# A change to a kernel

A Trainium2 kernel in Tile. Each change is traced through the code before it is run; then its result is given, and at the end why.

## The inputs

From the reference program:

~~~python
D_MODEL = 2048
BATCH = 1
SEQ = 256
DEPTH = 1
CHUNK = 64
D_MIX = D_MODEL
D_ATTN = D_MIX // 2
D_POOL = D_MIX - D_ATTN
HEAD_DIM = 128
N_HEADS = D_ATTN // HEAD_DIM
POOL_WINDOWS = (2, 4, 8, 16)
N_POOL_GROUPS = len(POOL_WINDOWS)
POOL_GROUP_DIM = D_POOL // N_POOL_GROUPS
D_FF = ((8 * D_MODEL // 3 + 127) // 128) * 128
Q_BLOCK = 128
N_MOD = 9
D_IN_PROJ = 3 * D_ATTN + N_HEADS + D_POOL
EPS = 1e-6
kernel_name = "hybrid_fox_pool_macaron_block"
_drawn_inputs = setup_inputs
def setup_inputs(seed: int = 0) -> dict:
    key = jax.random.key(seed)
    ks = jax.random.split(key, 20)
    L = DEPTH
    return {
        "x": _nrm(ks[0], (BATCH, SEQ, D_MODEL), 1.0),
        "c": _nrm(ks[1], (BATCH, D_MODEL), 1.0),
        "w_ada": _nrm(ks[2], (L, D_MODEL, N_MOD * D_MODEL), 0.5 * D_MODEL ** -0.5),
        "b_ada": _nrm(ks[3], (L, N_MOD * D_MODEL), 0.02),
        "ffn1_norm_g": 1.0 + _nrm(ks[4], (L, D_MODEL), 0.05),
        "ffn1_w_in": _nrm(ks[5], (L, D_MODEL, 2 * D_FF), D_MODEL ** -0.5),
        "ffn1_w_out": _nrm(ks[6], (L, D_FF, D_MODEL), D_FF ** -0.5),
        "mix_norm_g": 1.0 + _nrm(ks[7], (L, D_MODEL), 0.05),
        "w_in": _nrm(ks[8], (L, D_MODEL, D_IN_PROJ), D_MODEL ** -0.5),
        "b_forget": jax.random.uniform(ks[9], (L, N_HEADS), jnp.float32, 1.0, 4.0),
        "q_norm_g": 1.0 + _nrm(ks[10], (L, HEAD_DIM), 0.05),
        "k_norm_g": 1.0 + _nrm(ks[11], (L, HEAD_DIM), 0.05),
        "pool_w": _nrm(ks[12], (L, N_POOL_GROUPS, POOL_GROUP_DIM, POOL_GROUP_DIM), POOL_GROUP_DIM ** -0.5),
        "pool_scale": 1.0 + _nrm(ks[13], (L, D_POOL), 0.1),
        "w_out": _nrm(ks[14], (L, D_MIX, D_MODEL), D_MIX ** -0.5),
        "ffn2_norm_g": 1.0 + _nrm(ks[15], (L, D_MODEL), 0.05),
        "ffn2_w_in": _nrm(ks[16], (L, D_MODEL, 2 * D_FF), D_MODEL ** -0.5),
        "ffn2_w_out": _nrm(ks[17], (L, D_FF, D_MODEL), D_FF ** -0.5),
        "final_norm_g": 1.0 + _nrm(ks[18], (D_MODEL,), 0.05),
    }
def setup_inputs(seed=0):
    import zlib
    import numpy as np
    out = dict(_drawn_inputs(seed))
    spreads = {}
    factors = {'b_ada': 2.884,
     'ffn1_norm_g': 7.48,
     'mix_norm_g': 5.109,
     'q_norm_g': 8.0,
     'k_norm_g': 8.0,
     'pool_scale': 2.864,
     'ffn2_norm_g': 7.303}
    for name, (base, spread) in spreads.items():
        noise = np.random.default_rng([zlib.crc32(name.encode()), seed]).standard_normal(out[name].shape)
        drawn = base * np.exp(spread * noise) if base else spread * noise
        out[name] = __import__('jax').numpy.asarray(drawn.astype(out[name].dtype))
    for name, factor in factors.items():
        out[name] = (out[name] * factor).astype(out[name].dtype)
    return out
~~~

## The kernel

This version passes the check below.

~~~python
from contextlib import ExitStack
import numpy as np
import concourse.bass as bass
import concourse.tile as tile
from concourse import mybir
from concourse._compat import with_exitstack
from concourse.masks import make_identity
F32 = mybir.dt.float32
F32R = mybir.dt.float32r
AF = mybir.ActivationFunctionType
ALU = mybir.AluOpType
AX = mybir.AxisListType
P = 128
SEQ = 256
D = 2048
KD = D // P
FF = 5504
KF = FF // P
NH = 8
HD = 128
UT = 16
RAW, NCH, WB = 4, 2, 4
UN = UT * P
BLOCKS1 = (
    (range(0, 24), range(0, 1), 1.34),
    (range(0, 24), range(1, 3), 0.75),
    (range(24, KF), range(0, 3), 0.75),
    (range(KF), range(3, 8), 0.7),
    (range(KF), range(8, KD), 0.6),
)
BLOCKS2 = ((range(KF), range(0, 8), 0.5), (range(KF), range(8, KD), 0.5))
GROUP = 3
WINDOWS = (2, 4, 8, 16)
EPS = 1e-6
NEG = -3.0e38
QSCALE = float(HD) ** -0.5
PAD = 16
SH1, SC1, G1, SH2, SC2, G2, SH3, SC3, G3 = range(9)
V_ADA = 0
V_N1, V_N2, V_N3, V_NF = 144, 160, 176, 192
V_PS = 208
V_Q, V_K = 216, 217
V_BF = 218
V_END = 226
def ffn_in_plan(blocks):
    for pairs, ks, rate in blocks:
        n = GROUP if ks[0] == 0 else 1
        yield pairs[:n], ks, rate
        for j in pairs[n:]:
            yield (j,), ks, rate
def group_order(pairs, ks):
    if len(pairs) > 1:
        return [(k, j, half) for k in ks for j in pairs for half in range(2)]
    return [(k, j, half) for j in pairs for half in range(2) for k in ks]
def ffn_in_order(blocks):
    for pairs, ks, _ in ffn_in_plan(blocks):
        for k, j, half in group_order(pairs, ks):
            yield k, half * KF + j
def ffn_out_order():
    for d in range(KD):
        for k in range(KF):
            yield k, d
def mixer_qkv_order():
    for base in (8, 0, 16):
        for c in range(2):
            for k in range(KD):
                for i in range(4):
                    yield k, base + 4 * c + i
def mixer_u_order():
    for j in range(8):
        for k in range(KD):
            yield k, 24 + j
def pool_order():
    for g in range(4):
        for dt in range(2):
            for ct in range(2):
                yield 2 * g + ct, dt
def wout_order():
    for d in range(KD):
        for k in range(KD):
            yield k, d
@with_exitstack
def block_kernel(ctx, tc, xT, cvec, wada, wts, wf, vecs, out):
    nc = tc.nc
    const = ctx.enter_context(tc.tile_pool(name="const", bufs=1))
    big = ctx.enter_context(tc.tile_pool(name="big", bufs=1))
    wpool = ctx.enter_context(tc.tile_pool(name="wpool", bufs=1))
    work = ctx.enter_context(tc.tile_pool(name="work", bufs=2))
    psum = ctx.enter_context(tc.tile_pool(name="psum", bufs=4, space=bass.MemoryType.PSUM))
    def mm_tile():
        return psum.tile([P, 512], F32, tag="mm", name="mm", bufs=4)
    def sm_tile():
        return psum.tile([P, 512], F32, tag="sm", name="sm", bufs=4)
    def pair_tile(shape, dt, name):
        return big.tile(shape, dt, tag="pair", name=name, bufs=44)
    crow1 = [pair_tile([1, 512], F32, f"crow1{i}") for i in range(4)]
    for i in range(4):
        nc.sync.dma_start(out=crow1[i], in_=cvec[:, i * 512 : (i + 1) * 512])
    x = [const.tile([P, SEQ], F32, name=f"x{d}") for d in range(KD)]
    for d in range(KD):
        nc.sync.dma_start(out=x[d], in_=xT[:, d, :])
    vec = const.tile([P, V_END], F32, name="vec")
    nc.sync.dma_start(out=vec, in_=vecs)
    ones = const.tile([P, P], F32, name="ones")
    nc.vector.memset(ones, 1.0)
    mean_w = const.tile([P, 1], F32, name="mean_w")
    nc.vector.memset(mean_w, 1.0 / D)
    ident = const.tile([P, P], F32, name="ident")
    make_identity(nc, ident)
    eps_t = const.tile([P, 1], F32, name="eps_t")
    nc.vector.memset(eps_t, EPS)
    crow = const.tile([P, D], F32, name="crow")
    for i in range(4):
        pt = mm_tile()
        nc.tensor.matmul(pt, lhsT=ones[:1, :], rhs=crow1[i], start=True, stop=True)
        nc.scalar.activation(crow[:, i * 512 : (i + 1) * 512], pt, AF.Silu)
    mod = [const.tile([P, KD], F32, name=f"mod{s}") for s in range(9)]
    def ada(section, t):
        r = wpool.tile([P, D], F32, tag="raw", name="ada", bufs=RAW)
        nc.sync.dma_start(out=r, in_=wada[section * KD + t])
        def product():
            nc.vector.scalar_tensor_tensor(
                out=r, in0=r, scalar=1.0, in1=crow, op0=ALU.mult, op1=ALU.mult,
                accum_out=mod[section][:, t : t + 1],
            )
        return product
    def bias_ada(s):
        return vec[:, V_ADA + s * KD : V_ADA + (s + 1) * KD]
    todo = []
    state = {"unit": 0, "at": UT, "h": None, "l": None, "rate": 0.0, "credit": 0.0}
    def plan_sections(*sections):
        todo.extend((s, t, None) for s in sections for t in range(KD))
    begun = []
    def load_one():
        s, t, then = todo.pop(0)
        begun.append((s, t, ada(s, t), then))
    def end_begun():
        while begun:
            _, _, product, then = begun.pop(0)
            product()
            if then:
                then()
    def finish(section, tile_=None):
        while any(p[0] == section and (tile_ is None or p[1] == tile_) for p in todo):
            load_one()
        if any(p[0] == section and (tile_ is None or p[1] == tile_) for p in begun):
            end_begun()
    def split(dst_h, dst_l, src):
        nc.scalar.copy(out=dst_h, in_=src)
        nc.vector.tensor_sub(out=dst_l, in0=src, in1=dst_h.bitcast(F32))
    CH = UN // NCH
    def load_unit():
        raw = wpool.tile([P, UN], F32, tag="raw", name="raw", bufs=RAW)
        nc.sync.dma_start(out=raw, in_=wts[state["unit"]])
        state["h"], state["l"] = [], []
        for i in range(NCH):
            wh = wpool.tile([P, CH], F32R, tag="wh", name="wh", bufs=WB)
            wl = wpool.tile([P, CH], F32R, tag="wl", name="wl", bufs=WB)
            split(wh, wl, raw[:, i * CH : (i + 1) * CH])
            state["h"].append(wh)
            state["l"].append(wl)
        state["unit"] += 1
        state["at"] = 0
        end_begun()
        state["credit"] += state["rate"]
        while state["credit"] >= 1.0:
            state["credit"] -= 1.0
            if todo:
                load_one()
    def next_tiles(n=1):
        if state["at"] == UT:
            load_unit()
        a = state["at"]
        state["at"] += n
        i, o = divmod(a * P, CH)
        return state["h"][i][:, o : o + n * P], state["l"][i][:, o : o + n * P]
    def mm3(out_ap, hk, start, stop, shared=False):
        wh, wl = next_tiles()
        nc.tensor.matmul(out_ap, lhsT=wh, rhs=hk[:, 0, :], start=start, stop=False, skip_group_check=shared)
        nc.tensor.matmul(out_ap, lhsT=wh, rhs=hk[:, 1, :], start=False, stop=False, skip_group_check=shared)
        nc.tensor.matmul(out_ap, lhsT=wl, rhs=hk[:, 0, :], start=False, stop=stop, skip_group_check=shared)
    def rsqrt_cols(v, n, eps):
        s = work.tile([P, n], F32, tag="rs_s", name="rs_s")
        nc.scalar.activation(s, v, AF.Sqrt, bias=eps_t)
        ve = work.tile([P, n], F32, tag="rs_v", name="rs_v")
        nc.vector.tensor_scalar_add(out=ve, in0=v, scalar1=EPS)
        r0 = work.tile([P, n], F32, tag="rs_r0", name="rs_r0")
        nc.vector.reciprocal(out=r0, in_=s)
        t = work.tile([P, n], F32, tag="rs_t", name="rs_t")
        nc.vector.tensor_mul(out=t, in0=r0, in1=ve)
        nc.vector.scalar_tensor_tensor(out=t, in0=t, scalar=-0.5, in1=r0, op0=ALU.mult, op1=ALU.mult)
        r = work.tile([P, n], F32, tag="rs_r", name="rs_r")
        nc.vector.scalar_tensor_tensor(out=r, in0=t, scalar=1.5, in1=r0, op0=ALU.add, op1=ALU.mult)
        return r
    class Stats:
        def __init__(self):
            self.acc = None
        def add(self, d):
            sq = work.tile([P, SEQ], F32, tag="hu", name="sq", bufs=2)
            nc.scalar.activation(sq, x[d], AF.Square)
            if d == KD - 1:
                self.last = sq
            elif self.acc is None:
                self.acc = work.tile([P, SEQ], F32, tag="acc", name="acc", bufs=1)
                nc.vector.tensor_copy(out=self.acc, in_=sq)
            else:
                nc.vector.tensor_add(out=self.acc, in0=self.acc, in1=sq)
        def rms_row(self):
            st = sm_tile()
            for i, part in enumerate((self.acc, self.last)):
                for tt in range(2):
                    nc.tensor.matmul(
                        st[:, tt : tt + 1], lhsT=part[:, tt * P : (tt + 1) * P], rhs=mean_w,
                        start=i == 0 and tt == 0, stop=i == 1, skip_group_check=True,
                    )
            r = rsqrt_cols(st[:, 0:2], 2, EPS)
            rb = sm_tile()
            for tt in range(2):
                diag = work.tile([P, P], F32, tag="diag", name="diag")
                nc.vector.tensor_scalar_mul(out=diag, in0=ident, scalar1=r[:, tt : tt + 1])
                nc.tensor.matmul(rb[:, tt * P : (tt + 1) * P], lhsT=ones, rhs=diag, start=True, stop=True)
            rs = work.tile([P, SEQ], F32, tag="rrow", name="rrow", bufs=1)
            nc.scalar.copy(out=rs, in_=rb[:, :SEQ])
            return rs
    def make_h(d, rrow, a_col, b_col):
        u = work.tile([P, SEQ], F32, tag="hu", name="hu", bufs=2)
        nc.vector.scalar_tensor_tensor(out=u, in0=x[d], scalar=a_col, in1=rrow, op0=ALU.mult, op1=ALU.mult)
        h = big.tile([P, 2, SEQ], F32R, tag="h", name="h", bufs=16)
        nc.scalar.activation(h[:, 0, :], u, AF.Identity, bias=b_col)
        nc.vector.scalar_tensor_tensor(
            out=h[:, 1, :], in0=u, scalar=b_col, in1=h[:, 0, :].bitcast(F32), op0=ALU.add, op1=ALU.subtract
        )
        return h
    scales = {s: const.tile([P, KD], F32, name=f"a{s}") for s in (SC1, SC2, SC3)}
    shifts = {s: const.tile([P, KD], F32, name=f"b{s}") for s in (SC1, SC2, SC3)}
    def scale_shift(s_sc, s_sh, v_norm, c):
        a, b = scales[s_sc][:, c], shifts[s_sc][:, c]
        g = vec[:, v_norm : v_norm + KD][:, c]
        nc.vector.tensor_add(out=a, in0=mod[s_sc][:, c], in1=bias_ada(s_sc)[:, c])
        nc.vector.scalar_tensor_tensor(out=a, in0=a, scalar=1.0, in1=g, op0=ALU.add, op1=ALU.mult)
        nc.vector.tensor_add(out=b, in0=mod[s_sh][:, c], in1=bias_ada(s_sh)[:, c])
    def gate(s, factor):
        finish(s)
        g = const.tile([P, KD], F32, name=f"g{s}")
        nc.vector.tensor_add(out=g, in0=mod[s], in1=bias_ada(s))
        if factor != 1.0:
            nc.vector.tensor_scalar_mul(out=g, in0=g, scalar1=factor)
        return g
    def swiglu(ab, j):
        s = work.tile([P, SEQ], F32, tag="silu", name="silu")
        nc.scalar.activation(s, ab[:, :SEQ], AF.Silu)
        gf = work.tile([P, SEQ], F32, tag="hu", name="gf")
        nc.vector.tensor_mul(out=gf, in0=ab[:, SEQ:512], in1=s)
        gj = pair_tile([P, 2, SEQ], F32R, f"g{j}")
        split(gj[:, 0, :], gj[:, 1, :], gf)
        if j == KF - 1:
            warm = work.tile([P, 1], F32, tag="warm", name="warm")
            nc.scalar.activation(warm, s[:, :1], AF.Square)
            nc.scalar.activation(warm, warm, AF.Sqrt)
        return gj
    def ffn_in(h_of, blocks):
        spill, g = {}, [None] * KF
        for pairs, ks, rate in ffn_in_plan(blocks):
            state["rate"] = rate
            pts = {j: mm_tile() for j in pairs}
            many = len(pairs) > 1
            for k, j, half in group_order(pairs, ks):
                first = k == ks[0]
                mm3(
                    pts[j][:, half * SEQ : (half + 1) * SEQ], h_of(k),
                    first and not (many and half), k == ks[-1], shared=many,
                )
            for j in pairs:
                if ks[0] == 0:
                    spill[j] = pair_tile([P, 512], F32, f"spill{j}")
                    nc.scalar.copy(out=spill[j], in_=pts[j])
                    continue
                nc.vector.tensor_add(out=spill[j], in0=pts[j], in1=spill[j])
                if ks[-1] == KD - 1:
                    g[j] = swiglu(spill[j], j)
        return g
    def residual_out(ks, gate_t, after=None):
        st = Stats()
        for d in range(KD):
            pt = mm_tile()
            for k in range(len(ks)):
                mm3(pt[:, :SEQ], ks[k], k == 0, k == len(ks) - 1)
            nc.vector.scalar_tensor_tensor(
                out=x[d], in0=pt[:, :SEQ], scalar=gate_t[:, d : d + 1], in1=x[d], op0=ALU.mult, op1=ALU.add
            )
            st.add(d)
            if after:
                after(d)
        return st
    def modulated(s_sc, s_sh, v_norm, rrow_of):
        made = {}
        def make(k):
            if k not in made:
                c = slice(k, k + 1)
                scale_shift(s_sc, s_sh, v_norm, c)
                made[k] = make_h(k, rrow_of(), scales[s_sc][:, c], shifts[s_sc][:, c])
        def h_of(k):
            if k not in made:
                finish(s_sc, k)
                finish(s_sh, k)
                make(k)
            return made[k]
        return make, h_of
    st = Stats()
    for d in range(KD):
        st.add(d)
    rrow1 = st.rms_row()
    make1, h1_of = modulated(SC1, SH1, V_N1, lambda: rrow1)
    for k in range(KD):
        todo.append((SC1, k, None))
        todo.append((SH1, k, (lambda k=k: make1(k))))
    plan_sections(G1, SC2, SH2, G2)
    for k in range(KD):
        todo.append((SC3, k, None))
        todo.append((SH3, k, None))
    plan_sections(G3)
    g = ffn_in(h1_of, BLOCKS1)
    gate1 = gate(G1, 0.5)
    state["rate"] = 0.62
    st = residual_out(g, gate1)
    mask = pair_tile([P, 384], F32, "mask")
    nc.gpsimd.memset(mask, 0.0)
    for o in (0, 256):
        nc.gpsimd.affine_select(
            out=mask[:, o : o + P], in_=mask[:, o : o + P], compare_op=ALU.is_ge, fill=NEG,
            base=0, pattern=[[-1, P]], channel_multiplier=1,
        )
    tri = pair_tile([P, SEQ], F32, "tri")
    nc.gpsimd.memset(tri, 1.0)
    nc.gpsimd.affine_select(
        out=tri[:, :P], in_=tri[:, :P], compare_op=ALU.is_ge, fill=0.0,
        base=0, pattern=[[1, P]], channel_multiplier=-1,
    )
    sels = [pair_tile([NH, 4, P], F32, f"sel{i}") for i in range(2)]
    sel = [sels[h // 4][:, h % 4, :] for h in range(NH)]
    for h in range(NH):
        nc.vector.tensor_copy(out=sel[h], in_=ident[:NH, h : h + 1].to_broadcast([NH, P]))
    invs = [pair_tile([P, 2, SEQ], F32, f"inv{i}") for i in range(2)]
    inv = [invs[i // 2][:, i % 2, :] for i in range(4)]
    for i, w in enumerate(WINDOWS):
        nc.gpsimd.memset(inv[i], 1.0 / w)
        for t in range(w - 1):
            nc.gpsimd.memset(inv[i][:, t : t + 1], 1.0 / (t + 1))
    state["rate"] = 0.47
    finish(SC2)
    finish(SH2)
    scale_shift(SC2, SH2, V_N2, slice(0, KD))
    rrow2 = st.rms_row()
    h2 = [make_h(d, rrow2, scales[SC2][:, d : d + 1], shifts[SC2][:, d : d + 1]) for d in range(KD)]
    wfr = pair_tile([P, KD, NH], F32, "wfr")
    nc.sync.dma_start(out=wfr, in_=wf)
    wfh = pair_tile([P, KD, NH], F32R, "wfh")
    wfl = pair_tile([P, KD, NH], F32R, "wfl")
    split(wfh, wfl, wfr)
    fcol = pair_tile([P, 2, NH], F32, "fcol")
    frow = pair_tile([NH, SEQ], F32, "frow")
    nlf = work.tile([P, 2, NH], F32, tag="nlf", name="nlf", bufs=1)
    def forget_logits():
        zf = work.tile([P, 2, NH], F32, tag="zf", name="zf", bufs=1)
        fp = sm_tile()
        for tt in range(2):
            ts_ = slice(tt * P, (tt + 1) * P)
            o = fp[:, tt * NH : (tt + 1) * NH]
            for k in range(KD):
                nc.tensor.matmul(o, lhsT=h2[k][:, 0, ts_], rhs=wfh[:, k, :], start=k == 0, stop=False)
                nc.tensor.matmul(o, lhsT=h2[k][:, 1, ts_], rhs=wfh[:, k, :], start=False, stop=False)
                nc.tensor.matmul(o, lhsT=h2[k][:, 0, ts_], rhs=wfl[:, k, :], start=False, stop=k == KD - 1)
        for tt in range(2):
            nc.vector.tensor_add(
                out=zf[:, tt, :], in0=fp[:, tt * NH : (tt + 1) * NH], in1=vec[:, V_BF : V_BF + NH]
            )
        ez = work.tile([P, 2, NH], F32, tag="ez", name="ez", bufs=1)
        nc.scalar.activation(ez, zf, AF.Abs)
        nc.scalar.activation(ez, ez, AF.Exp, scale=-1.0)
        nc.scalar.activation(ez, ez, AF.Ln, bias=1.0)
        nc.vector.scalar_tensor_tensor(out=nlf, in0=zf, scalar=0.0, in1=ez, op0=ALU.min, op1=ALU.subtract)
        nc.vector.tensor_scalar_mul(out=nlf, in0=nlf, scalar1=-1.0)
    def forget_columns():
        fcp = sm_tile()
        nc.tensor.matmul(fcp[:, 0:NH], lhsT=tri[:, :P], rhs=nlf[:, 0, :], start=True, stop=True)
        nc.tensor.matmul(fcp[:, NH : 2 * NH], lhsT=ones, rhs=nlf[:, 0, :], start=True, stop=False)
        nc.tensor.matmul(fcp[:, NH : 2 * NH], lhsT=tri[:, :P], rhs=nlf[:, 1, :], start=False, stop=True)
        nc.vector.tensor_copy(out=fcol, in_=fcp[:, : 2 * NH].rearrange("p (a b) -> p a b", a=2))
    def forget_rows():
        frp = sm_tile()
        for tt in range(2):
            nc.tensor.matmul(
                frp[:NH, tt * P : (tt + 1) * P], lhsT=fcol[:, tt, :], rhs=ident, start=True, stop=True
            )
        nc.vector.tensor_copy(out=frow, in_=frp[:NH, :SEQ])
    def project(c):
        pts = [mm_tile() for _ in range(2)]
        for k in range(KD):
            wh, wl = next_tiles(4)
            for tt in range(2):
                hh, hl = (h2[k][:, i, tt * P : (tt + 1) * P] for i in range(2))
                nc.tensor.matmul(pts[tt], lhsT=hh, rhs=wh, start=k == 0, stop=False)
                nc.tensor.matmul(pts[tt], lhsT=hh, rhs=wl, start=False, stop=False)
                nc.tensor.matmul(pts[tt], lhsT=hl, rhs=wh, start=False, stop=k == KD - 1)
        return pts
    def norm_heads(pts, name):
        qr = [pair_tile([P, 4, HD], F32, f"qr{name}{tt}") for tt in range(2)]
        ss = work.tile([P, 8], F32, tag="ss", name="ss")
        for tt in range(2):
            nc.scalar.copy(out=qr[tt], in_=pts[tt].rearrange("p (a b) -> p a b", a=4))
            for i in range(4):
                junk = work.tile([P, HD], F32, tag="diag", name="junk")
                nc.scalar.activation(
                    junk, qr[tt][:, i, :], AF.Square, accum_out=ss[:, tt * 4 + i : tt * 4 + i + 1]
                )
        vq = work.tile([P, 8], F32, tag="vq", name="vq")
        nc.vector.tensor_scalar_mul(out=vq, in0=ss, scalar1=1.0 / HD)
        r = rsqrt_cols(vq, 8, EPS)
        for tt in range(2):
            for i in range(4):
                nc.scalar.activation(
                    qr[tt][:, i, :], qr[tt][:, i, :], AF.Copy, scale=r[:, tt * 4 + i : tt * 4 + i + 1]
                )
        return qr
    def turn_heads(qr, v_col, name):
        halves = [pair_tile([P, 2, SEQ], F32, f"qt{name}{i}") for i in range(2)]
        for tt in range(2):
            tp = sm_tile()
            for i in range(4):
                nc.tensor.transpose(tp[:, i * P : (i + 1) * P], qr[tt][:, i, :], ident)
            for i in range(2):
                nc.scalar.activation(
                    halves[i][:, :, tt * P : (tt + 1) * P],
                    tp[:, i * 2 * P : (i + 1) * 2 * P].rearrange("p (a b) -> p a b", a=2),
                    AF.Copy, scale=vec[:, v_col : v_col + 1],
                )
        return [halves[i][:, j, :] for i in range(2) for j in range(2)]
    def keep_values(pts, c):
        for tt in range(2):
            v = pair_tile([P, 512], F32, f"v{c}{tt}")
            nc.scalar.copy(out=v, in_=pts[tt])
            values.append(v)
    values, kT, qT = [], [], []
    k0 = norm_heads(project(0), "k0")
    forget_logits()
    k1 = norm_heads(project(1), "k1")
    kT += turn_heads(k0, V_K, "k0")
    forget_columns()
    q0 = norm_heads(project(0), "q0")
    kT += turn_heads(k1, V_K, "k1")
    forget_rows()
    q1 = norm_heads(project(1), "q1")
    qT += turn_heads(q0, V_Q, "q0")
    keep_values(project(0), 0)
    qT += turn_heads(q1, V_Q, "q1")
    keep_values(project(1), 1)
    mix = [None] * 16
    probs, turned = {}, {}
    parts = (slice(0, P), slice(P, 384))
    def attend1(h):
        fb = sm_tile()
        nc.tensor.matmul(fb[:, :SEQ], lhsT=sel[h], rhs=frow, start=True, stop=True)
        lg = sm_tile()
        nc.tensor.matmul(lg[:, :P], lhsT=qT[h][:, :P], rhs=kT[h][:, :P], start=True, stop=True)
        nc.tensor.matmul(lg[:, P:384], lhsT=qT[h][:, P:], rhs=kT[h], start=True, stop=True)
        dec = pair_tile([P, 384], F32, f"dec{h}")
        nc.vector.scalar_tensor_tensor(
            out=dec[:, :P], in0=fb[:, :P], scalar=fcol[:, 0, h : h + 1], in1=mask[:, :P],
            op0=ALU.subtract, op1=ALU.add,
        )
        nc.vector.scalar_tensor_tensor(
            out=dec[:, P:384], in0=fb[:, :SEQ], scalar=fcol[:, 1, h : h + 1], in1=mask[:, P:384],
            op0=ALU.subtract, op1=ALU.add,
        )
        lo = pair_tile([P, 384], F32, f"lo{h}")
        nc.vector.scalar_tensor_tensor(
            out=lo, in0=lg[:, :384], scalar=QSCALE, in1=dec, op0=ALU.mult, op1=ALU.add
        )
        mx = work.tile([P, 2], F32, tag="mx", name="mx")
        sums = work.tile([P, 2], F32, tag="sums", name="sums")
        for tt in range(2):
            nc.vector.reduce_max(out=mx[:, tt : tt + 1], in_=lo[:, parts[tt]], axis=AX.X)
        nc.vector.tensor_scalar_mul(out=mx, in0=mx, scalar1=-1.0)
        for tt in range(2):
            nc.scalar.activation(
                lo[:, parts[tt]], lo[:, parts[tt]], AF.Exp, bias=mx[:, tt : tt + 1],
                accum_out=sums[:, tt : tt + 1],
            )
        rs = work.tile([P, 2], F32, tag="rs", name="rs")
        nc.vector.reciprocal(out=rs, in_=sums)
        for tt in range(2):
            nc.scalar.activation(lo[:, parts[tt]], lo[:, parts[tt]], AF.Copy, scale=rs[:, tt : tt + 1])
        probs[h] = lo
    def attend2(h):
        tp = sm_tile()
        for i in range(3):
            nc.tensor.transpose(tp[:, i * P : (i + 1) * P], probs[h][:, i * P : (i + 1) * P], ident)
        turned[h] = pair_tile([P, 384], F32, f"pT{h}")
        nc.scalar.copy(out=turned[h], in_=tp[:, :384])
    def attend3(h):
        c, o = divmod(h, 4)
        hs = slice(o * HD, (o + 1) * HD)
        pT = turned[h]
        av = sm_tile()
        nc.tensor.matmul(av[:, :SEQ], lhsT=values[2 * c][:, hs], rhs=pT[:, :SEQ], start=True, stop=False)
        nc.tensor.matmul(av[:, P:SEQ], lhsT=values[2 * c + 1][:, hs], rhs=pT[:, SEQ:384], start=False, stop=True)
        mix[h] = pair_tile([P, 2, SEQ], F32R, f"mix{h}")
        nc.scalar.copy(out=mix[h][:, 0, :], in_=av[:, :SEQ])
        nc.vector.tensor_sub(out=mix[h][:, 1, :], in0=av[:, :SEQ], in1=mix[h][:, 0, :].bitcast(F32))
    pooled = {}
    def pool_tile(j):
        pt = mm_tile()
        for k in range(KD):
            mm3(pt[:, :SEQ], h2[k], k == 0, k == KD - 1)
        gi = j // 2
        u = pair_tile([P, PAD + SEQ], F32, f"u{j}")
        nc.gpsimd.memset(u[:, :PAD], 0.0)
        nc.scalar.copy(out=u[:, PAD:], in_=pt[:, :SEQ])
        cur, n, w, at = u, PAD + SEQ, 1, 0
        while w < WINDOWS[gi]:
            nxt = pair_tile([P, PAD + SEQ], F32, f"win{j}{w}")
            nc.vector.tensor_add(out=nxt[:, at + w : n], in0=cur[:, at + w : n], in1=cur[:, at : n - w])
            at += w
            cur, w = nxt, 2 * w
        pm = pair_tile([P, SEQ], F32, f"pm{j}")
        nc.vector.tensor_mul(out=pm, in0=cur[:, PAD:], in1=inv[gi])
        nc.vector.tensor_sub(out=pm, in0=pm, in1=u[:, PAD:])
        pooled[j] = pair_tile([P, 2, SEQ], F32R, f"pool{j}")
        split(pooled[j][:, 0, :], pooled[j][:, 1, :], pm)
    def pool_map(gi):
        for dt in range(2):
            pt = mm_tile()
            for ct in range(2):
                mm3(pt[:, :SEQ], pooled[2 * gi + ct], ct == 0, ct == 1)
            j = 2 * gi + dt
            ps = vec[:, V_PS + j : V_PS + j + 1]
            m = pair_tile([P, 2, SEQ], F32R, f"mix{8 + j}")
            nc.scalar.activation(m[:, 0, :], pt[:, :SEQ], AF.Copy, scale=ps)
            nc.vector.scalar_tensor_tensor(
                out=m[:, 1, :], in0=pt[:, :SEQ], scalar=ps, in1=m[:, 0, :].bitcast(F32),
                op0=ALU.mult, op1=ALU.subtract,
            )
            mix[8 + j] = m
    begin = ((0,), (1, 2), (3,), (4, 5), (6,), (7,), (), ())
    for j in range(8):
        pool_tile(j)
        for h in begin[j]:
            attend1(h)
        for h in begin[j - 1] if j >= 1 else ():
            attend2(h)
        for h in begin[j - 2] if j >= 2 else ():
            attend3(h)
    for gi in range(4):
        pool_map(gi)
    gate2 = gate(G2, 1.0)
    warm = work.tile([P, 1], F32, tag="warm", name="warm")
    nc.scalar.activation(warm, probs[7][:, :1], AF.Square)
    nc.scalar.activation(warm, warm, AF.Sqrt)
    st = residual_out(mix, gate2)
    while todo and not (todo[0][0] == SC3 and todo[0][1] >= len(BLOCKS2[0][1])):
        load_one()
    end_begun()
    rrow3 = st.rms_row()
    make3, h3_of = modulated(SC3, SH3, V_N3, lambda: rrow3)
    for k in range(len(BLOCKS2[0][1])):
        make3(k)
    todo[:] = [(s, t, (lambda k=t: make3(k)) if s == SH3 else then) for s, t, then in todo]
    g = ffn_in(h3_of, BLOCKS2)
    gate3 = gate(G3, 0.5)
    ys = [pair_tile([P, 2, SEQ], F32, f"y{i}") for i in range(KD // 2)]
    def scaled(d):
        nc.scalar.activation(ys[d // 2][:, d % 2, :], x[d], AF.Copy, scale=vec[:, V_NF + d : V_NF + d + 1])
    st = residual_out(g, gate3, scaled)
    rrow4 = st.rms_row()
    for i in range(KD // 2):
        nc.vector.tensor_mul(
            out=ys[i], in0=ys[i], in1=rrow4.rearrange("p (a b) -> p a b", a=1).to_broadcast([P, 2, SEQ])
        )
        nc.sync.dma_start(out=out[:, 2 * i : 2 * i + 2, :], in_=ys[i])
def _tiles(w, order):
    kt, ct = w.shape[0] // P, w.shape[1] // P
    t = w.reshape(kt, P, ct, P)
    ks, cs = (np.array(i) for i in zip(*order))
    picked = t[ks, :, cs, :]
    n = len(ks) // UT
    return picked.reshape(n, UT, P, P).transpose(0, 2, 1, 3).reshape(n, P, UN)
def _cols(v):
    return np.ascontiguousarray(v.reshape(-1, P).T)
def kernel(**inputs):
    import concourse.bacc as bacc
    from concourse.bass_utils import run_bass_kernel_spmd
    a = {k: np.asarray(v) for k, v in inputs.items()}
    w_in = a["w_in"][0]
    w_qkvu = np.concatenate([w_in[:, :3072], w_in[:, 3080:]], axis=1)
    ffn1_in, ffn1_out = a["ffn1_w_in"][0], a["ffn1_w_out"][0]
    ffn2_in, ffn2_out = a["ffn2_w_in"][0], a["ffn2_w_out"][0]
    wts = np.concatenate(
        [
            _tiles(ffn1_in, ffn_in_order(BLOCKS1)),
            _tiles(ffn1_out, ffn_out_order()),
            _tiles(w_qkvu, list(mixer_qkv_order()) + list(mixer_u_order())),
            _tiles(a["pool_w"][0].reshape(1024, 256), pool_order()),
            _tiles(a["w_out"][0], wout_order()),
            _tiles(ffn2_in, ffn_in_order(BLOCKS2)),
            _tiles(ffn2_out, ffn_out_order()),
        ],
        axis=0,
    )
    wada = np.ascontiguousarray(a["w_ada"][0].T).reshape(144, P, D)
    wf = np.ascontiguousarray(w_in[:, 3072:3080].reshape(KD, P, NH).transpose(1, 0, 2))
    vecs = np.concatenate(
        [
            _cols(a["b_ada"][0]),
            _cols(a["ffn1_norm_g"][0]),
            _cols(a["mix_norm_g"][0]),
            _cols(a["ffn2_norm_g"][0]),
            _cols(a["final_norm_g"]),
            _cols(a["pool_scale"][0]),
            _cols(a["q_norm_g"][0]),
            _cols(a["k_norm_g"][0]),
            np.broadcast_to(a["b_forget"][0], (P, NH)),
        ],
        axis=1,
    )
    xT = np.ascontiguousarray(a["x"][0].T.reshape(KD, P, SEQ).transpose(1, 0, 2))
    arrays = {
        "xT": xT, "cvec": a["c"], "wada": wada, "wts": wts, "wf": wf,
        "vecs": np.ascontiguousarray(vecs),
    }
    nc = bacc.Bacc("TRN2", target_bir_lowering=False, num_devices=1, dynamic_dma_scratch_size=1024)
    args = [
        nc.dram_tensor(f"in_{n}", v.shape, mybir.dt.from_np(v.dtype), kind="ExternalInput").ap()
        for n, v in arrays.items()
    ]
    o = nc.dram_tensor("out_0", (P, KD, SEQ), F32, kind="ExternalOutput").ap()
    with tile.TileContext(nc, schedule_with_timeline_sim=True) as tc:
        block_kernel(tc, *args, o)
    r = run_bass_kernel_spmd(nc, [{f"in_{n}": v for n, v in arrays.items()}], core_ids=[0])
    got = r.results[0]["out_0"]
    return np.ascontiguousarray(got.transpose(1, 0, 2).reshape(D, SEQ).T)[None]
~~~

## The check

Each version is built for the chip and then run in the instruction-level simulator with its race detector on. The run must end, and the outputs must be finite and agree with the reference within bounds. A version can fail by a data race, a semaphore race, a deadlock, NaN or inf, wrong values, a read of memory that it has not written, or a refusal by the build. The simulator fills memory that was never written with NaN and refuses most reads of bytes that still belong to an earlier tile. Tile gives a tile its slot at its first write; tiles of one tag take their slots in the order in which the code first writes them, while other ready work may be reordered; a deadlock over slots is found when the kernel is built.

## Change 1, to the kernel above

~~~diff
--- before.py
+++ after.py
@@ -18,18 +18,14 @@
 KF = FF // P
 NH = 8
 HD = 128
-UT = 16
-RAW, NCH, WB = 4, 2, 4
+UT = 8
 UN = UT * P
-BLOCKS1 = (
-    (range(0, 24), range(0, 1), 1.34),
-    (range(0, 24), range(1, 3), 0.75),
-    (range(24, KF), range(0, 3), 0.75),
-    (range(KF), range(3, 8), 0.7),
-    (range(KF), range(8, KD), 0.6),
-)
-BLOCKS2 = ((range(KF), range(0, 8), 0.5), (range(KF), range(8, KD), 0.5))
+AHEAD, RAW, RADA = 3, 4, 2
 GROUP = 3
+TILE_PAIR = 0.655
+FAST, SLOW = 0.39, 0.2
+WAVE1 = (1, 13.5, 6.0)
+WAVE2 = (8, 13.5, 6.0)
 WINDOWS = (2, 4, 8, 16)
 EPS = 1e-6
 NEG = -3.0e38
@@ -42,18 +38,25 @@
 V_Q, V_K = 216, 217
 V_BF = 218
 V_END = 226
-def ffn_in_plan(blocks):
-    for pairs, ks, rate in blocks:
-        n = GROUP if ks[0] == 0 else 1
-        yield pairs[:n], ks, rate
-        for j in pairs[n:]:
-            yield (j,), ks, rate
+def ffn_in_plan(wave, group):
+    first, step, delay = wave
+    done, now = [0] * KF, 0.0
+    while min(done) < KD:
+        j = 0
+        while j < KF:
+            ready = min(KD, first + max(0, int((now - delay) / step)))
+            n = group if now == 0.0 else 1
+            if done[j] < ready:
+                yield range(j, j + n), range(done[j], ready)
+                now += n * TILE_PAIR * (ready - done[j])
+                done[j : j + n] = [ready] * n
+            j += n
 def group_order(pairs, ks):
     if len(pairs) > 1:
         return [(k, j, half) for k in ks for j in pairs for half in range(2)]
     return [(k, j, half) for j in pairs for half in range(2) for k in ks]
-def ffn_in_order(blocks):
-    for pairs, ks, _ in ffn_in_plan(blocks):
+def ffn_in_order(wave, group):
+    for pairs, ks in ffn_in_plan(wave, group):
         for k, j, half in group_order(pairs, ks):
             yield k, half * KF + j
 def ffn_out_order():
@@ -93,12 +96,12 @@
         return psum.tile([P, 512], F32, tag="sm", name="sm", bufs=4)
     def pair_tile(shape, dt, name):
         return big.tile(shape, dt, tag="pair", name=name, bufs=44)
-    crow1 = [pair_tile([1, 512], F32, f"crow1{i}") for i in range(4)]
+    crow1 = wpool.tile([1, D], F32, tag="ada", name="crow1", bufs=RADA)
+    nc.sync.dma_start(out=crow1, in_=cvec)
+    xs = [const.tile([P, 4, SEQ], F32, name=f"x{i}") for i in range(4)]
     for i in range(4):
-        nc.sync.dma_start(out=crow1[i], in_=cvec[:, i * 512 : (i + 1) * 512])
-    x = [const.tile([P, SEQ], F32, name=f"x{d}") for d in range(KD)]
-    for d in range(KD):
-        nc.sync.dma_start(out=x[d], in_=xT[:, d, :])
+        nc.sync.dma_start(out=xs[i], in_=xT[:, 4 * i : 4 * i + 4, :])
+    x = [xs[d // 4][:, d % 4, :] for d in range(KD)]
     vec = const.tile([P, V_END], F32, name="vec")
     nc.sync.dma_start(out=vec, in_=vecs)
     ones = const.tile([P, P], F32, name="ones")
@@ -109,14 +112,10 @@
     make_identity(nc, ident)
     eps_t = const.tile([P, 1], F32, name="eps_t")
     nc.vector.memset(eps_t, EPS)
+    mod = [const.tile([P, KD], F32, name=f"mod{s}") for s in range(9)]
     crow = const.tile([P, D], F32, name="crow")
-    for i in range(4):
-        pt = mm_tile()
-        nc.tensor.matmul(pt, lhsT=ones[:1, :], rhs=crow1[i], start=True, stop=True)
-        nc.scalar.activation(crow[:, i * 512 : (i + 1) * 512], pt, AF.Silu)
-    mod = [const.tile([P, KD], F32, name=f"mod{s}") for s in range(9)]
     def ada(section, t):
-        r = wpool.tile([P, D], F32, tag="raw", name="ada", bufs=RAW)
+        r = wpool.tile([P, D], F32, tag="ada", name="ada", bufs=RADA)
         nc.sync.dma_start(out=r, in_=wada[section * KD + t])
         def product():
             nc.vector.scalar_tensor_tensor(
@@ -127,53 +126,78 @@
     def bias_ada(s):
         return vec[:, V_ADA + s * KD : V_ADA + (s + 1) * KD]
     todo = []
-    state = {"unit": 0, "at": UT, "h": None, "l": None, "rate": 0.0, "credit": 0.0}
+    begun = []
+    chains = []
+    state = {"loaded": 0, "split": 0, "at": UT, "piece": -1, "cur": None, "credit": 0.0}
+    ready = []
     def plan_sections(*sections):
         todo.extend((s, t, None) for s in sections for t in range(KD))
-    begun = []
     def load_one():
         s, t, then = todo.pop(0)
-        begun.append((s, t, ada(s, t), then))
-    def end_begun():
-        while begun:
-            _, _, product, then = begun.pop(0)
-            product()
-            if then:
-                then()
+        begun.append((s, t, state["piece"], ada(s, t), then))
+    def end_one():
+        _, _, _, product, then = begun.pop(0)
+        product()
+        if then:
+            then()
+    def later(*steps):
+        chains.append(list(steps))
+    def step_chains(most=None):
+        if most is None:
+            for c in chains:
+                c.pop(0)()
+            chains[:] = [c for c in chains if c]
+        else:
+            while len(chains) > most:
+                for f in chains.pop(0):
+                    f()
+    def wanted(p, section, tile_):
+        return p[0] == section and (tile_ is None or p[1] == tile_)
     def finish(section, tile_=None):
-        while any(p[0] == section and (tile_ is None or p[1] == tile_) for p in todo):
+        while any(wanted(p, section, tile_) for p in todo):
+            if len(begun) == RADA:
+                end_one()
             load_one()
-        if any(p[0] == section and (tile_ is None or p[1] == tile_) for p in begun):
-            end_begun()
+        while any(wanted(p, section, tile_) for p in begun):
+            end_one()
     def split(dst_h, dst_l, src):
         nc.scalar.copy(out=dst_h, in_=src)
         nc.vector.tensor_sub(out=dst_l, in0=src, in1=dst_h.bitcast(F32))
-    CH = UN // NCH
-    def load_unit():
-        raw = wpool.tile([P, UN], F32, tag="raw", name="raw", bufs=RAW)
-        nc.sync.dma_start(out=raw, in_=wts[state["unit"]])
-        state["h"], state["l"] = [], []
-        for i in range(NCH):
-            wh = wpool.tile([P, CH], F32R, tag="wh", name="wh", bufs=WB)
-            wl = wpool.tile([P, CH], F32R, tag="wl", name="wl", bufs=WB)
-            split(wh, wl, raw[:, i * CH : (i + 1) * CH])
-            state["h"].append(wh)
-            state["l"].append(wl)
-        state["unit"] += 1
+    raws = []
+    def load_piece():
+        if state["loaded"] < wts.shape[0]:
+            raw = wpool.tile([P, UN], F32, tag="raw", name="raw", bufs=RAW)
+            nc.sync.dma_start(out=raw, in_=wts[state["loaded"]])
+            raws.append(raw)
+            state["loaded"] += 1
+    def split_piece():
+        if raws:
+            raw = raws.pop(0)
+            wh = wpool.tile([P, UN], F32R, tag="wh", name="wh", bufs=AHEAD + 1)
+            wl = wpool.tile([P, UN], F32R, tag="wl", name="wl", bufs=AHEAD + 1)
+            split(wh, wl, raw)
+            ready.append((wh, wl))
+    def next_piece():
+        state["piece"] += 1
+        state["cur"] = ready.pop(0)
         state["at"] = 0
-        end_begun()
-        state["credit"] += state["rate"]
-        while state["credit"] >= 1.0:
+        split_piece()
+        load_piece()
+        state["credit"] += FAST if todo and todo[0][0] in (SC1, SH1, SC3, SH3) else SLOW_OF[0]
+        if state["credit"] >= 1.0 and todo and len(begun) < RADA:
             state["credit"] -= 1.0
-            if todo:
-                load_one()
+            load_one()
+        state["credit"] = min(state["credit"], 2.0)
+        step_chains()
+        if begun and state["piece"] - begun[0][2] >= AHEAD + 1:
+            end_one()
+    SLOW_OF = [SLOW]
     def next_tiles(n=1):
         if state["at"] == UT:
-            load_unit()
+            next_piece()
         a = state["at"]
         state["at"] += n
-        i, o = divmod(a * P, CH)
-        return state["h"][i][:, o : o + n * P], state["l"][i][:, o : o + n * P]
+        return tuple(w[:, a * P : (a + n) * P] for w in state["cur"])
     def mm3(out_ap, hk, start, stop, shared=False):
         wh, wl = next_tiles()
         nc.tensor.matmul(out_ap, lhsT=wh, rhs=hk[:, 0, :], start=start, stop=False, skip_group_check=shared)
@@ -195,23 +219,26 @@
     class Stats:
         def __init__(self):
             self.acc = None
+            self.parts = None
         def add(self, d):
-            sq = work.tile([P, SEQ], F32, tag="hu", name="sq", bufs=2)
+            sq = work.tile([P, SEQ], F32, tag="act", name="sq", bufs=2)
             nc.scalar.activation(sq, x[d], AF.Square)
             if d == KD - 1:
                 self.last = sq
+                step_chains(0)
             elif self.acc is None:
-                self.acc = work.tile([P, SEQ], F32, tag="acc", name="acc", bufs=1)
+                self.acc = work.tile([P, SEQ], F32, tag="gf", name="acc", bufs=2)
                 nc.vector.tensor_copy(out=self.acc, in_=sq)
             else:
                 nc.vector.tensor_add(out=self.acc, in0=self.acc, in1=sq)
         def rms_row(self):
             st = sm_tile()
-            for i, part in enumerate((self.acc, self.last)):
+            parts = self.parts or (self.acc, self.last)
+            for i, part in enumerate(parts):
                 for tt in range(2):
                     nc.tensor.matmul(
                         st[:, tt : tt + 1], lhsT=part[:, tt * P : (tt + 1) * P], rhs=mean_w,
-                        start=i == 0 and tt == 0, stop=i == 1, skip_group_check=True,
+                        start=i == 0 and tt == 0, stop=i == len(parts) - 1, skip_group_check=True,
                     )
             r = rsqrt_cols(st[:, 0:2], 2, EPS)
             rb = sm_tile()
@@ -222,14 +249,19 @@
             rs = work.tile([P, SEQ], F32, tag="rrow", name="rrow", bufs=1)
             nc.scalar.copy(out=rs, in_=rb[:, :SEQ])
             return rs
-    def make_h(d, rrow, a_col, b_col):
+    def make_h(d, rrow, a_col, b_col, wait=False):
         u = work.tile([P, SEQ], F32, tag="hu", name="hu", bufs=2)
         nc.vector.scalar_tensor_tensor(out=u, in0=x[d], scalar=a_col, in1=rrow, op0=ALU.mult, op1=ALU.mult)
         h = big.tile([P, 2, SEQ], F32R, tag="h", name="h", bufs=16)
         nc.scalar.activation(h[:, 0, :], u, AF.Identity, bias=b_col)
-        nc.vector.scalar_tensor_tensor(
-            out=h[:, 1, :], in0=u, scalar=b_col, in1=h[:, 0, :].bitcast(F32), op0=ALU.add, op1=ALU.subtract
-        )
+        def low():
+            nc.vector.scalar_tensor_tensor(
+                out=h[:, 1, :], in0=u, scalar=b_col, in1=h[:, 0, :].bitcast(F32), op0=ALU.add, op1=ALU.subtract
+            )
+        if wait:
+            later(low)
+        else:
+            low()
         return h
     scales = {s: const.tile([P, KD], F32, name=f"a{s}") for s in (SC1, SC2, SC3)}
     shifts = {s: const.tile([P, KD], F32, name=f"b{s}") for s in (SC1, SC2, SC3)}
@@ -246,22 +278,26 @@
         if factor != 1.0:
             nc.vector.tensor_scalar_mul(out=g, in0=g, scalar1=factor)
         return g
-    def swiglu(ab, j):
-        s = work.tile([P, SEQ], F32, tag="silu", name="silu")
-        nc.scalar.activation(s, ab[:, :SEQ], AF.Silu)
-        gf = work.tile([P, SEQ], F32, tag="hu", name="gf")
-        nc.vector.tensor_mul(out=gf, in0=ab[:, SEQ:512], in1=s)
-        gj = pair_tile([P, 2, SEQ], F32R, f"g{j}")
-        split(gj[:, 0, :], gj[:, 1, :], gf)
-        if j == KF - 1:
-            warm = work.tile([P, 1], F32, tag="warm", name="warm")
-            nc.scalar.activation(warm, s[:, :1], AF.Square)
-            nc.scalar.activation(warm, warm, AF.Sqrt)
-        return gj
-    def ffn_in(h_of, blocks):
+    def swiglu(ab, j, g):
+        t = {}
+        def one():
+            t["s"] = work.tile([P, SEQ], F32, tag="act", name="silu", bufs=2)
+            nc.scalar.activation(t["s"], ab[:, :SEQ], AF.Silu)
+        def two():
+            t["g"] = work.tile([P, SEQ], F32, tag="gf", name="gf", bufs=2)
+            nc.vector.tensor_mul(out=t["g"], in0=ab[:, SEQ:512], in1=t["s"])
+            g[j] = pair_tile([P, 2, SEQ], F32R, f"g{j}")
+            nc.scalar.copy(out=g[j][:, 0, :], in_=t["g"])
+        def three():
+            nc.vector.tensor_sub(out=g[j][:, 1, :], in0=t["g"], in1=g[j][:, 0, :].bitcast(F32))
+        return one, two, three
+    def preload_sqrt(after):
+        warm = work.tile([P, 1], F32, tag="warm", name="warm")
+        nc.scalar.activation(warm, after, AF.Square)
+        nc.scalar.activation(warm, warm, AF.Sqrt)
+    def ffn_in(h_of, wave, group):
         spill, g = {}, [None] * KF
-        for pairs, ks, rate in ffn_in_plan(blocks):
-            state["rate"] = rate
+        for pairs, ks in ffn_in_plan(wave, group):
             pts = {j: mm_tile() for j in pairs}
             many = len(pairs) > 1
             for k, j, half in group_order(pairs, ks):
@@ -271,15 +307,27 @@
                     first and not (many and half), k == ks[-1], shared=many,
                 )
             for j in pairs:
-                if ks[0] == 0:
+                steps = []
+                if ks[0] > 0:
+                    nc.vector.tensor_add(out=spill[j], in0=pts[j], in1=spill[j])
+                if ks[-1] == KD - 1:
+                    step_chains(1)
+                    one, two, three = swiglu(pts[j] if ks[0] == 0 else spill[j], j, g)
+                    if ks[0] == 0:
+                        one()
+                        later(two, three)
+                    else:
+                        later(one, two, three)
+                elif ks[0] == 0:
                     spill[j] = pair_tile([P, 512], F32, f"spill{j}")
-                    nc.scalar.copy(out=spill[j], in_=pts[j])
-                    continue
-                nc.vector.tensor_add(out=spill[j], in0=pts[j], in1=spill[j])
-                if ks[-1] == KD - 1:
-                    g[j] = swiglu(spill[j], j)
+                    if len(ks) == 1 and j % 3 == 2:
+                        nc.vector.tensor_copy(out=spill[j], in_=pts[j])
+                    else:
+                        nc.scalar.copy(out=spill[j], in_=pts[j])
+        step_chains(0)
+        preload_sqrt(g[0][:, 0, :1].bitcast(F32))
         return g
-    def residual_out(ks, gate_t, after=None):
+    def residual_out(ks, gate_t, s_gate=None, after=None):
         st = Stats()
         for d in range(KD):
             pt = mm_tile()
@@ -293,36 +341,64 @@
                 after(d)
         return st
     def modulated(s_sc, s_sh, v_norm, rrow_of):
-        made = {}
-        def make(k):
+        made, whole = {}, set()
+        def make(k, wait=False):
             if k not in made:
                 c = slice(k, k + 1)
                 scale_shift(s_sc, s_sh, v_norm, c)
-                made[k] = make_h(k, rrow_of(), scales[s_sc][:, c], shifts[s_sc][:, c])
+                made[k] = make_h(k, rrow_of(), scales[s_sc][:, c], shifts[s_sc][:, c], wait)
         def h_of(k):
             if k not in made:
                 finish(s_sc, k)
                 finish(s_sh, k)
                 make(k)
+            if k not in whole:
+                step_chains(0)
+                whole.add(k)
             return made[k]
         return make, h_of
-    st = Stats()
-    for d in range(KD):
-        st.add(d)
-    rrow1 = st.rms_row()
-    make1, h1_of = modulated(SC1, SH1, V_N1, lambda: rrow1)
+    order = (mybir.EngineType.DVE, mybir.EngineType.Activation, mybir.EngineType.SP, mybir.EngineType.PE)
+    hand = ExitStack()
+    hand.enter_context(tc.manual_schedule(engines=set(order)))
     for k in range(KD):
         todo.append((SC1, k, None))
-        todo.append((SH1, k, (lambda k=k: make1(k))))
+        todo.append((SH1, k, (lambda k=k: make1(k, True))))
     plan_sections(G1, SC2, SH2, G2)
     for k in range(KD):
         todo.append((SC3, k, None))
         todo.append((SH3, k, None))
     plan_sections(G3)
-    g = ffn_in(h1_of, BLOCKS1)
+    st = Stats()
+    sq4 = [big.tile([P, 2, SEQ], F32, tag="h", name=f"sq{i}", bufs=16) for i in range(8)]
+    for i in range(4):
+        pt = mm_tile()
+        nc.tensor.matmul(pt, lhsT=ones[:1, :], rhs=crow1[:, i * 512 : (i + 1) * 512], start=True, stop=True)
+        nc.scalar.activation(crow[:, i * 512 : (i + 1) * 512], pt, AF.Silu)
+        for j in range(2):
+            nc.scalar.activation(sq4[2 * i + j], xs[i][:, 2 * j : 2 * j + 2, :], AF.Square)
+    preload_sqrt(sq4[7][:, 0, :1])
+    for i in range(1, 8):
+        nc.vector.tensor_add(out=sq4[0], in0=sq4[0], in1=sq4[i])
+    st.parts = (sq4[0][:, 0, :], sq4[0][:, 1, :])
+    load_one()
+    load_one()
+    for _ in range(RAW):
+        load_piece()
+    rrow1 = st.rms_row()
+    make1, h1_of = modulated(SC1, SH1, V_N1, lambda: rrow1)
+    end_one()
+    load_one()
+    end_one()
+    load_one()
+    step_chains(0)
+    for _ in range(AHEAD):
+        split_piece()
+        load_piece()
+    g = ffn_in(h1_of, WAVE1, 1)
     gate1 = gate(G1, 0.5)
-    state["rate"] = 0.62
+    SLOW_OF[0] = 0.36
     st = residual_out(g, gate1)
+    hand.close()
     mask = pair_tile([P, 384], F32, "mask")
     nc.gpsimd.memset(mask, 0.0)
     for o in (0, 256):
@@ -346,7 +422,6 @@
         nc.gpsimd.memset(inv[i], 1.0 / w)
         for t in range(w - 1):
             nc.gpsimd.memset(inv[i][:, t : t + 1], 1.0 / (t + 1))
-    state["rate"] = 0.47
     finish(SC2)
     finish(SH2)
     scale_shift(SC2, SH2, V_N2, slice(0, KD))
@@ -553,30 +628,34 @@
     for gi in range(4):
         pool_map(gi)
     gate2 = gate(G2, 1.0)
-    warm = work.tile([P, 1], F32, tag="warm", name="warm")
-    nc.scalar.activation(warm, probs[7][:, :1], AF.Square)
-    nc.scalar.activation(warm, warm, AF.Sqrt)
+    preload_sqrt(probs[7][:, :1])
+    hand = ExitStack()
+    hand.enter_context(tc.manual_schedule(engines=set(order)))
     st = residual_out(mix, gate2)
-    while todo and not (todo[0][0] == SC3 and todo[0][1] >= len(BLOCKS2[0][1])):
-        load_one()
-    end_begun()
+    while begun or (todo[0][0] == SC3 and todo[0][1] < WAVE2[0]) or todo[0][0] == SH3 and todo[0][1] < WAVE2[0]:
+        if len(begun) == RADA or not (todo[0][0] in (SC3, SH3) and todo[0][1] < WAVE2[0]):
+            end_one()
+        else:
+            load_one()
     rrow3 = st.rms_row()
     make3, h3_of = modulated(SC3, SH3, V_N3, lambda: rrow3)
-    for k in range(len(BLOCKS2[0][1])):
+    for k in range(WAVE2[0]):
         make3(k)
-    todo[:] = [(s, t, (lambda k=t: make3(k)) if s == SH3 else then) for s, t, then in todo]
-    g = ffn_in(h3_of, BLOCKS2)
+    todo[:] = [(s, t, (lambda k=t: make3(k, True)) if s == SH3 else then) for s, t, then in todo]
+    SLOW_OF[0] = SLOW
+    g = ffn_in(h3_of, WAVE2, GROUP)
     gate3 = gate(G3, 0.5)
     ys = [pair_tile([P, 2, SEQ], F32, f"y{i}") for i in range(KD // 2)]
     def scaled(d):
         nc.scalar.activation(ys[d // 2][:, d % 2, :], x[d], AF.Copy, scale=vec[:, V_NF + d : V_NF + d + 1])
-    st = residual_out(g, gate3, scaled)
+    st = residual_out(g, gate3, after=scaled)
     rrow4 = st.rms_row()
     for i in range(KD // 2):
         nc.vector.tensor_mul(
             out=ys[i], in0=ys[i], in1=rrow4.rearrange("p (a b) -> p a b", a=1).to_broadcast([P, 2, SEQ])
         )
         nc.sync.dma_start(out=out[:, 2 * i : 2 * i + 2, :], in_=ys[i])
+    hand.close()
 def _tiles(w, order):
     kt, ct = w.shape[0] // P, w.shape[1] // P
     t = w.reshape(kt, P, ct, P)
@@ -596,12 +675,12 @@
     ffn2_in, ffn2_out = a["ffn2_w_in"][0], a["ffn2_w_out"][0]
     wts = np.concatenate(
         [
-            _tiles(ffn1_in, ffn_in_order(BLOCKS1)),
+            _tiles(ffn1_in, ffn_in_order(WAVE1, 1)),
             _tiles(ffn1_out, ffn_out_order()),
             _tiles(w_qkvu, list(mixer_qkv_order()) + list(mixer_u_order())),
             _tiles(a["pool_w"][0].reshape(1024, 256), pool_order()),
             _tiles(a["w_out"][0], wout_order()),
-            _tiles(ffn2_in, ffn_in_order(BLOCKS2)),
+            _tiles(ffn2_in, ffn_in_order(WAVE2, GROUP)),
             _tiles(ffn2_out, ffn_out_order()),
         ],
         axis=0,
~~~

### Trace

1. The diff, hunk by hunk.
- Constants: `UT` 16→8, so `UN` is 1024; `AHEAD, RAW, RADA = 3, 4, 2`; waves replace blocks.
- `ffn_in_plan` is a timed generator; the host packing uses the same one.
- `crow1` moves from tag `pair` to tag `ada`; `x` becomes views of four `xs` tiles.
- `ada` tiles get their own tag with 2 slots. `todo`, `begun`, `chains`, `finish` are rewritten.
- Weights: `load_piece`, `split_piece`, `next_piece`; `raw` has 4 slots of 4 KiB, `wh`/`wl` 4 each of 4 KiB.
- `Stats`: `sq` in tag `act`, `acc` in tag `gf`; optional `parts`.
- `make_h` can defer its low half. `swiglu` is three deferred steps.
- Startup squares use tag `h`. `tc.manual_schedule` covers DVE, Activation, SP and PE over the first FFN, and again from the `w_out` product to the end.
- `residual_out(g, gate3, after=scaled)` keeps writing `ys`, tag `pair`, 44 slots.

2. Does the space still fit? const: 16384+904+512+4+512+4+8192+576+384+192 = 27664 bytes. big: 44·2048 + 16·2048 = 122880. wpool: `ada` 16384, `raw` 16384, `wh` 16384, `wl` 16384 = 65536. work: `hu`, `act`, `gf` 6144, `rrow` 1024, `diag` 1024, the small tags about 696 = 8888. The total is 224968 against 229376 less the 1024 requested as scratch, 228352. The old total was 1024 lower, because `acc`+`silu` were 3 KiB and `act`+`gf` are 4 KiB. It fits before small padding, with 3384 bytes left.

3. Do the unit counts divide by 8? FFN in: 1376/8 = 172; FFN out: 688/8 = 86; qkv 384, u 128, pool 16 and w_out 256 all divide. `next_tiles(4)` starts at 0 or 4. No piece straddles a matrix.

4. Does the plan end? Wave 1, first sweep: pairs 0..29 take k=0 at 0.655 each, now = 19.65. Pair 30 sees ready = 1+int(13.65/13.5) = 2 and takes 0..1. Pair 41 sees now = 34.06 and ready 3. The sweep ends near 37.99, with ready 3 above `done[0]` = 1, so sweep 2 advances. Each sweep costs at least 28 units, so ready rises faster than one per sweep. Wave 2 starts with `range(0,3)`, k 0..7, now 15.72. Past now = 114, near j = 21, ready is 16 and pairs finish with `ks[0] == 0`; the code has that branch. It terminates.

5. Startup slots of `ada`: `crow1` takes one, the first `load_one` the other, the second waits for the four matmuls that read `crow1`, which precede it. After that each `load_one` follows an `end_one`. `sq4` takes 8 of the 16 `h` slots and is last read in `rms_row`; `h` of k=8 needs one only later. Closed.

6. Weights: before `next_piece`, `ready` holds 3 and the old current piece has all its matmuls emitted. `split_piece` then makes 2+1+1 = 4 tiles, equal to `AHEAD + 1`. `raws` goes from 4 to 3, then `load_piece` makes 4 again, and its slot's readers, the `split` pair, are already emitted. Closed in program order.

7. Can deferred steps hold slots too long? A low step is one step and is run at the next piece, or by `step_chains(0)` in `h_of`. `swiglu` calls follow `step_chains(1)`, so at most two chains hold `act`, `gf` or a PSUM `mm` tile. `acc` in `gf` is made after `step_chains(0)` at the end of `ffn_in`. Closed.

8. Pair slots inside `ffn_in`: up to 43 spills are live. With all 43 live, the first `g` tile written takes slot 44. `two` for pair j emits the multiply that last reads `spill[j]` before it writes `g[j]`, so `g[1]` can take spill 0's slot. The `mix` tiles were read in `residual_out(mix, gate2)` already. Closed.

9. The SC3/SH3 drain before `rrow3`: by credit, roughly 21 of the 32 tiles are loaded. The loop empties `begun`. An SH3 tile already ended with `then` None is made later by `h_of`, whose `finish` finds nothing left and whose `make(k)` reads a written `mod` column. Values stay right.

10. The last `residual_out`: which `pair` tiles are live? All 43 `g` tiles, since every output d runs `for k in range(len(ks))` over `g[0]`..`g[42]`. Their last reads are the matmuls of d = 15. That leaves 44−43 = 1 slot.
- d=0: `scaled(0)` writes `ys[0]`, first write, slot 44.
- d=1: `scaled(1)` writes the second half of `ys[0]`.
- d=2: `scaled(2)` runs `nc.scalar.activation(ys[1][:, 0, :], x[2], AF.Copy, ...)`, the first write of `ys[1]`. It needs a 45th slot. None frees until `g[0]` is last read, at d = 15.

11. Why did this not stop the old version? There, ready ACT work such as the copy in `split` could be placed ahead of the waiting `scaled(2)`, so PE kept receiving weights through d = 15 and the `g` tiles were released. Now the region is inside `tc.manual_schedule(engines=set(order))`, and `order` holds `mybir.EngineType.Activation`. `hand.close()` comes only after the output loop. The name and the hand-placed deferral of steps mean that these engines keep code order; the printed lines do not include its body.

12. Follow that order. One d uses 43 tiles, 5.4 pieces. After d=2 about 13 remaining outputs need roughly 70 more pieces, while at most 3 are split ahead. Every further `nc.scalar.copy(out=dst_h, in_=src)` stands behind `scaled(2)` on ACT. ACT waits for a `g` slot; that waits for PE at d = 15; PE waits for `wh` from ACT. The cycle closes. Nothing else frees a `pair` slot: `ys[0]` is read after the loop, and the spills are already counted as gone.

13. In the first manual region, `residual_out(g, gate1)` has no `after`, and `mask` is created after `hand.close()`, so that region has no such write.

14. Weighing: packing, space, PSUM flags and weight slots hold. The one fault is the first write of `ys[1]` at d = 2 with 43 `g` tiles and `ys[0]` filling 44 slots, while ACT is held to code order. It does not depend on timing, and slot allocation would meet it at build time. The remaining doubt is how `manual_schedule` treats order. The forecast is a deadlock over `pair` slots, found by the build.

Verdict before the run: it deadlocks (chance of passing: 8 in 100).

### Result

The version deadlocked.

~~~text
DeadlockException: Deadlock detected!
Tile raw_18872 (needed by I-18873, InstDMACopy from kernel.py::170) is waiting for a slot of tag 'raw' (without tag= or offset=, a tile's tag is its name) of pool 'wpool' (bufs=4); all of that tag's slots are held by raw_18746, raw_18776, raw_18806, raw_18836.
Tile y1_18331 (needed by I-18845, InstActivation from kernel.py::650) is waiting for a slot of tag 'pair' of pool 'big' (bufs=44); all of that tag's slots are held by g0_17614, g10_18211, g11_18246, g12_18264, g13_18292, g14_18307, g15_18314, g16_18321, g17_14284, g18_14415, g19_14543, g1_17683, g20_14674, g21_14805, g22_14936, g23_15067, g24_15195, g25_15326, g26_15457, g27_15588, g28_15719, g29_15847, g2_17752, g30_15978, g31_16107, g32_16235, g33_16363, g34_16491, g35_16619, g36_16747, g37_16875, g38_17003, g39_17131, g3_17821, g40_17259, g41_17387, g42_17515, g4_17892, g5_17929, g6_17998,  [cut]
If the tiles on a line above must be live at the same time, raise bufs= for their tag or give some of them another tag.
  line 715, in kernel: with tile.TileContext(nc, schedule_with_timeline_sim=True) as tc:
~~~

## Trying a fix

Steps 10 to 12 found this fault: the message shows y1_18331 waiting in I-18845 for tag 'pair' (bufs=44), and raw_18872 waiting behind four raw tiles. The holder list is cut. A repair must supply slots outside `pair`; tag `h` has 16 idle ones of equal size.

~~~diff
--- before.py
+++ after.py
@@ -646,5 +646,5 @@
     g = ffn_in(h3_of, WAVE2, GROUP)
     gate3 = gate(G3, 0.5)
-    ys = [pair_tile([P, 2, SEQ], F32, f"y{i}") for i in range(KD // 2)]
+    ys = [big.tile([P, 2, SEQ], F32, tag="h", name=f"y{i}", bufs=16) for i in range(KD // 2)]
     def scaled(d):
         nc.scalar.activation(ys[d // 2][:, d % 2, :], x[d], AF.Copy, scale=vec[:, V_NF + d : V_NF + d + 1])
~~~

The eight `ys` tiles take 8 of the 16 `h` slots. The last readers of those slots are matmuls of `ffn_in`, ahead of the product that `scaled(0)` needs, so no write of `ys` waits for a `g` tile. Tag, shape and space total stay as they were, at 2 KiB a tile. The remaining risk is a second fault hidden by the build failure: a race or wrong values from the deferred steps. The traced order makes that the smaller chance. Chance of passing: 84 in 100.

The patched version passed the check.

The pass confirms that the `pair` slots were the only fault the check finds in this version; it does not test a chip. The patch cures the fault, adds no order and keeps all of the change. Two sentences of the try need correcting. The patch does change the tag of `ys`, from `pair` to `h`; what stays is the slot count and slot size of both tags. And a repair need not use slots outside `pair`: it may also move the writes. Another place to mend is `after=scaled`: the `scaled` calls could follow the product, which gives up their overlap with it. Raising `bufs` to 51 would need 14336 bytes more, against the 3384 of step 2.

## Why change 1 failed

The rule is Tile's slot allocation: a tile takes its slot at its first write and waits while all slots of its tag are held. Under code order, work behind that write on the same engine waits too. The older kernel had the same 44 slots and the same `ys` in `pair`, but outside a manual region: ready splits could likely be placed ahead of the waiting `scaled(2)`.

On a chip. The build stops while the instructions are being ordered, so no program exists and nothing reaches a chip.

The trace in hindsight. The forecast was right. Steps 10 and 12 decided it, and both waits in the message agree with them.

Step 4 is false in "near j = 21". Summing the first sweep of wave 2 gives now = 109.385 before pair 16 and 119.21 before pair 17, so ready is 16 from j = 17. The message fits: `g17_14284` has the lowest number among the `g` tiles printed. The slot count is unchanged, since all 43 are live either way. Step 4 is also false in "Each sweep costs at least 28 units": the last sweep of wave 1 only gives pair 0 its last two k and pairs 1 and 2 their last one, four times 0.655, or 2.62 units. The plan still ends, because ready is 16 by then.

Step 9 counts low with "roughly 21". The credits bring the last G2 tile about 36 pieces into the 66 of the mixer, so about 30 of those pieces and the 32 of `w_out` run at `FAST = 0.39`, which gives about 24 loaded tiles. The drain loop works the same way with either count.

Steps 11 and 12 rest on a guess about the unprinted body of `manual_schedule`; the deadlock supports it. The pass of the patched version bears out that the space fits and that the weight slots close.

To carry over. When a region is put under manual order, recount each tag for every first write inside it: a tile that could wait for a slot while ready work was placed ahead of it can now block the very work on its engine that would free that slot.
